# A change to a kernel

A Trainium2 kernel in raw Bass. Each change is traced through the code before it is run; then its result is given, and at the end why.

## The inputs

From the reference program:

~~~python
D_MODEL = 1024
BATCH = 1
SEQ = 512
DEPTH = 1
CHUNK = 64
QUERY_BLOCK = 2 * CHUNK
SB_HEADS = 8
SB_HEAD_DIM = 64
SB_WIDTH = SB_HEADS * SB_HEAD_DIM
CONV_GROUPS = 8
CONV_WIDTH = D_MODEL // 2
CONV_K = 3
N_BRANCHES = 2
IN_WIDTH = 3 * SB_WIDTH + 3 * CONV_WIDTH + N_BRANCHES * D_MODEL
PEER_HEADS = 8
PEER_QUERY_DIM = 256
PEER_HALF = PEER_QUERY_DIM // 2
N_KEYS = 128
N_EXPERTS = N_KEYS * N_KEYS
PEER_TOPK = 16
PEER_TOKEN_BLOCK = 128
RMS_EPS = 1e-6
kernel_name = 'hybrid_stickbreak_shortconv_peer'
_drawn_inputs = setup_inputs
def setup_inputs(seed: int = 0) -> dict:
    key = jax.random.key(seed)
    ks = jax.random.split(key, 16)
    f32 = jnp.float32
    nrm = lambda k, shape, s: jax.random.normal(k, shape, f32) * s
    return {
        'x': nrm(ks[0], (BATCH, SEQ, D_MODEL), 1.0),
        'norm_mix': 1.0 + nrm(ks[1], (DEPTH, D_MODEL), 0.02),
        'w_in': nrm(ks[2], (DEPTH, D_MODEL, IN_WIDTH), D_MODEL ** -0.5),
        'conv_w': nrm(ks[3], (DEPTH, CONV_K, 1, CONV_WIDTH), CONV_K ** -0.5),
        'conv_b': nrm(ks[4], (DEPTH, CONV_WIDTH), 0.01),
        'w_branch_a': nrm(ks[5], (DEPTH, SB_WIDTH, D_MODEL), SB_WIDTH ** -0.5),
        'w_branch_b': nrm(ks[6], (DEPTH, CONV_WIDTH, D_MODEL), CONV_WIDTH ** -0.5),
        'w_out': nrm(ks[7], (DEPTH, D_MODEL, D_MODEL), D_MODEL ** -0.5),
        'norm_ffn': 1.0 + nrm(ks[8], (DEPTH, D_MODEL), 0.02),
        'w_q': nrm(ks[9], (DEPTH, D_MODEL, PEER_HEADS * PEER_QUERY_DIM), D_MODEL ** -0.5),
        'sub_keys': nrm(ks[10], (DEPTH, PEER_HEADS, 2, N_KEYS, PEER_HALF), PEER_HALF ** -0.5),
        'expert_u': nrm(ks[11], (DEPTH, N_EXPERTS, D_MODEL), D_MODEL ** -0.5),
        'expert_v': nrm(ks[12], (DEPTH, N_EXPERTS, D_MODEL), PEER_HEADS ** -0.5),
        'final_norm': 1.0 + nrm(ks[13], (D_MODEL,), 0.02),
    }
def setup_inputs(seed=0):
    import zlib
    import numpy as np
    out = dict(_drawn_inputs(seed))
    spreads = {}
    factors = {'conv_b': 4.98, 'final_norm': 7.535, 'norm_ffn': 2.675}
    for name, (base, spread) in spreads.items():
        noise = np.random.default_rng([zlib.crc32(name.encode()), seed]).standard_normal(out[name].shape)
        drawn = base * np.exp(spread * noise) if base else spread * noise
        out[name] = __import__('jax').numpy.asarray(drawn.astype(out[name].dtype))
    for name, factor in factors.items():
        out[name] = (out[name] * factor).astype(out[name].dtype)
    return out
~~~

## The kernel

This version passes the check below. Parts that the changes do not touch are left out, as marked.

~~~python
from contextlib import ExitStack
import numpy as np
import concourse.bass as bass
from concourse import mybir
F = mybir.dt.float32
R = mybir.dt.float32r
U32 = mybir.dt.uint32
ALU = mybir.AluOpType
ACT = mybir.ActivationFunctionType
X = mybir.AxisListType.X
ds = bass.ds
P = 128
T = 512
D = 1024
NB = T // P
C = D // P
SBW = 512
CW = 512
HEADS = 8
PAIRS = HEADS // 2
HD = 64
CT = CW // P
KEYS = 128
LISTS = 16
TOPK = 16
EPS = 1e-6
NEG = -3.0e38
FAR = -1.0e30
KB = 1024
PRIMED = 1
# ... lines 31 to 34 left out
ROW = {0: 0, 1: 512, 3: 896, 2: 1024}
ZW = 1280
DB = NB - 1
DT = DB * P
SPARSE = NB - 1
SLOTS = HEADS * TOPK
STEPS = KEYS
RING, RING_D = 5, 7
class Map:
    def __init__(self, nc, base):
        self.nc, self.base = nc, base
    def put(self, name, kb, shape, dt=F):
        return self.nc.alloc_sbuf_tensor_at(name, shape, dt, offset=self.base + int(kb * KB))
def mix_program(nc, sem, psum, m, a, acc, sT, const, u_raw, u_in, u_view, score, rank, gain, st):
    ident, iota, tri, ones, causal, gap, vecs = (const[k] for k in (
        "ident", "iota", "tri", "ones", "causal", "gap", "vecs"))
# ... lines 51 to 90 left out
    S = {n: sem(n) for n in (
# ... lines 92 to 109 left out
    with nc.Block() as block:
        @block.sync
        def _(sp_):
# ... lines 113 to 116 left out
            for r0, n, src in ((0, C, a["norm_mix"][0].rearrange("(c p) -> c p", p=P)),
# ... lines 118 to 120 left out
                sp_.dma_start(rows[r0:r0 + n, :], src).then_inc(S["rows_in"], 16)
            sp_.dma_start(gain[:], a["norm_ffn"].broadcast_to([P, D])).then_inc(S["gain_in"], 16)
            def load(slot, r, src):
                sp_.wait_ge(S["rows_in"], 64)
                sp_.wait_ge(w_lo[slot], r + PRIMED)
                n = src.shape[1]
                sp_.dma_start(raw[slot][:, 0:n, :], src).then_inc(raw_in[slot], 16)
# ... lines 128 to 146 left out
            for i in range(2):
                sp_.dma_start(u_raw[i][:].unsqueeze(1), u_view[:, i:i + 1, :]).then_inc(u_in[i], 16)
        @block.gpsimd
        def _(pool):
            nc.gpsimd.memset(ones[:], 1.0)
            nc.gpsimd.memset(zeros[:], 0.0)
            nc.gpsimd.iota(count[:], pattern=[[1, P]], base=0, channel_multiplier=0).then_inc(S["made"], 1)
            pool.wait_ge(S["made"], 1)
            nc.gpsimd.tensor_copy(iota[:], count[:])
            for out_, in_, op, fill, step, per in (
# ... lines 157 to 162 left out
            last.then_inc(S["consts"], 1)
            pool.wait_ge(S["consts"], 1)
            nc.gpsimd.tensor_copy(tri_r[:], tri[:])
            nc.gpsimd.tensor_copy(ones_r[:], ones[:]).then_inc(S["sum_consts"], 1)
            def split(slot, r):
                pool.wait_ge(w_hi[slot], r + 1)
                nc.gpsimd.tensor_tensor(wl[slot][:], raw[slot][:], wh[slot][:].bitcast(F),
                                        ALU.subtract).then_inc(w_lo[slot], 1)
# ... lines 171 to 181 left out
            def chunk(out, slot, hi, lo, i, at, first, last):
                for n, (w, x) in enumerate(((wh, hi), (wh, lo), (wl, hi))):
                    done = nc.tensor.matmul(out, w[slot][:, at, :], x[:, i, :],
                                            start=(first and n == 0), stop=(last and n == 2))
                return done
            def three_pass(out, slot, hi, lo, chunks, w0=0):
                for i in range(chunks):
                    last = chunk(out, slot, hi, lo, i, w0 + i, i == 0, i == chunks - 1)
                return last
            def project(slot, r, hi, lo):
                pe.wait_ge(w_lo[slot], r + 1 + PRIMED)
                pe.wait_ge(taken[slot], r)
                three_pass(pj[slot][:], slot, hi, lo, C).then_inc(tile_done[slot], 1)
# ... lines 195 to 213 left out
            def scores(p, e):
                pe.wait_ge(taken[1], p * 2 + 1)
                if e == 0:
                    pe.wait_ge(S["t_used"], p * 2 + PRIMED)
                else:
                    pe.wait_ge(S["z_copied"], p * 2 + 1)
                h = slice(e * HD, (e + 1) * HD)
                for kb, o in ROW.items():
                    last = nc.tensor.matmul(zt[o // T][:, o % T:o % T + T - kb * P], kT[h, kb * P:(kb + 1) * P],
                                            qT[h, kb * P:], start=True, stop=True)
                last.then_inc(S["z_full"], 1)
            def sums(p, e):
                pe.wait_ge(S["sp_lo"], p * 2 + e + 1)
                pe.wait_ge(S["z_copied"], p * 2 + 2)
                pe.wait_ge(S["t_used"], p * 2 + e + PRIMED)
                for kb, o in ROW.items():
                    for jb in range(kb, NB):
                        for half in (sph, spl):
                            last = nc.tensor.matmul(
                                zt[o // T][:, o % T + (jb - kb) * P:o % T + T - kb * P], (tri_r if jb == kb else ones_r)[:],
                                half[:, e, ROW[jb]:ROW[jb] + T - jb * P], start=(jb == kb and half is sph),
                                stop=(jb == NB - 1 and half is spl))
                last.then_inc(S["t_full"], 1)
            def outputs(p):
                pe.wait_ge(S["av_lo"], p + PRIMED)
                pe.wait_ge(S["v_ready"], p + 1)
                for e in range(2):
                    h = slice(e * HD, (e + 1) * HD)
                    pe.wait_ge(S["att_ready"], p * 2 + e + 1)
                    for kb in range(NB):
                        last = nc.tensor.matmul(av[h, kb * P:], v[:, kb, h], z[:, e, ROW[kb]:ROW[kb] + T - kb * P],
                                                start=(kb == 0), stop=(kb == NB - 1))
                last.then_inc(S["av_full"], 1)
            def transpose_v(p):
                pe.wait_ge(taken[2], p * 2 + 1)
                for b in range(NB):
                    last = nc.tensor.transpose(tp[:, b * P:(b + 1) * P], vT[:, b * P:(b + 1) * P], ident[:])
                last.then_inc(S["vT_full"], 1)
# ... lines 252 to 293 left out
            def transpose_keys(g):
                for q in range(4):
                    last = nc.tensor.transpose(zt[1 + g % 2][:, q * P:(q + 1) * P], key[:, 4 * g + q, :], ident[:])
                last.then_inc(S["key_T"], 1)
            def transpose_out(slot, i):
                pe.wait_ge(taken[slot], i + (L4 + 1))
                pe.wait_ge(S["x_added"], i * 2 + slot + PRIMED)
                for b in range(NB):
                    last = nc.tensor.transpose(tp[:, b * P:(b + 1) * P], ot[slot][:, b * P:(b + 1) * P], ident[:])
                last.then_inc(S["oT_full"], 1)
# ... lines 304 to 326 left out
            def score_list(slot, i):
                pe.wait_ge(taken[slot], i + (L4 + C // 2 + 1))
                pe.wait_ge(S["s_out"], i * 2 + PRIMED)
                at = slice(i * 2 + slot, i * 2 + slot + 1) if isinstance(i, int) else ds(i * 2 + slot, 1)
                for b in range(NB):
                    last = nc.tensor.matmul(zt[slot][:, b * P:(b + 1) * P], ot[slot][:, b * P:(b + 1) * P],
                                            keyT[:, at, :], start=True, stop=True)
                last.then_inc(S["s_full"], 1)
# ... lines 335 to 345 left out
        def _(act):
            def squares(half, columns):
                for b in range(NB):
                    nc.scalar.activation(squared[:, b, columns], acc[:, b, columns], ACT.Square,
                                         accum_out=ss[:, half, b:b + 1]).then_inc(S["sq_done"], 1)
            def normed(first):
                act.wait_ge(S["var_ready"], first + 1)
                nc.scalar.activation(rs, var, ACT.Sqrt).then_inc(S["root_ready"], 1)
                act.wait_ge(S["scales"], first + 1)
                for b in range(NB // 2, NB):
                    nc.scalar.activation(xn[:, b, :], acc[:, b, :], ACT.Copy, scale=rs[:, b:b + 1]).then_inc(S["xn_more"], 1)
            def norm_hi(first, gain):
                for c in range(C):
                    act.wait_ge(S["xT_full"], first + c + 1)
                    nc.scalar.activation(xh[:, c, :], nb_ring[c % 4][:], ACT.Copy,
                                         scale=vecs[:, gain + c:gain + c + 1]).then_inc(S["xT_hi"], 1)
            def copy_scores(p, e):
                act.wait_ge(S["z_full"], p * 2 + e + 1)
                for b, n in enumerate((T, T, ZW - 2 * T)):
                    last = nc.scalar.activation(z[:, e, b * T:b * T + n], zt[b][:, 0:n], ACT.Copy)
                last.then_inc(S["z_copied"], 1)
            def softplus(p, e):
                act.wait_ge(S["abs_done"], p * 2 + e + 1)
                nc.scalar.activation(sp[:, e, :], sp[:, e, :], ACT.Exp, scale=-1.0).then_inc(S["soft_done"], 1)
                act.wait_ge(S["soft_done"], p * 4 + 2 * e + 1)
                nc.scalar.activation(sp[:, e, :], sp[:, e, :], ACT.Ln, bias=1.0).then_inc(S["soft_done"], 1)
            def softplus_hi(p, e):
                act.wait_ge(S["sp_ready"], p * 2 + e + 1)
                nc.scalar.activation(sph[:, e, :], sp[:, e, :], ACT.Copy).then_inc(S["sp_hi"], 1)
            def exps(p, e):
                act.wait_ge(S["arg_ready"], p * 2 + e + 1)
                nc.scalar.activation(z[:, e, :], z[:, e, :], ACT.Exp).then_inc(S["att_ready"], 1)
            def attention_hi(p):
                act.wait_ge(S["av_full"], p + 1)
                nc.scalar.activation(ath[:, ds(p, 1), :] if not isinstance(p, int) else ath[:, p:p + 1, :],
                                     av[:], ACT.Copy).then_inc(S["av_hi"], 1)
            def take(slot, r, out, func=ACT.Copy, scale=1.0):
                act.wait_ge(tile_done[slot], r + 1)
                nc.scalar.activation(out, pj[slot][:], func, scale=scale).then_inc(taken[slot], 1)
            def high(slot, r):
                act.wait_ge(raw_in[slot], r * 16 + 16)
                act.wait_ge(tile_done[slot], r)
                nc.scalar.activation(wh[slot][:], raw[slot][:], ACT.Copy).then_inc(w_hi[slot], 1)
            def both_highs(c):
                act.wait_ge(S["raw_b"], c * 16 + 16)
                high(2, c + (PAIRS + CT))
# ... lines 392 to 401 left out
            def conv_hi(t):
                at = slice(t, t + 1) if isinstance(t, int) else ds(t, 1)
                act.wait_ge(S["cv_y"], t + 1)
                nc.scalar.activation(cvh[:, at, :], cy[:].unsqueeze(1), ACT.Copy).then_inc(S["cv_hi"], 1)
            def pair(p, r, before=None):
                high(2, r)
# ... lines 408 to 433 left out
            def gated(r, c, before=None):
# ... lines 435 to 450 left out
                act.wait_ge(S["mg_sum"], c + 1)
                nc.scalar.activation(mgh[:, at, :], ga[:].unsqueeze(1), ACT.Copy).then_inc(S["mg_hi"], 1)
                act.wait_ge(S["mg_lo"], c + 1)
            gated(R0, 0, before=PAIRS - 1)
            with act.Fori(R0 + 1, L4) as r:
                gated(r, r - R0)
            def take_keys(g):
                act.wait_ge(S["key_T"], g + 1)
                nc.scalar.activation(keyT[:, 4 * g:4 * g + 4, :], zt[1 + g % 2][:], ACT.Copy).then_inc(S["key_ready"], 1)
            take_keys(0)
            take_keys(1)
# ... lines 462 to 480 left out
            def take_query(i, slot):
                act.wait_ge(S["s_full"], i * 2 + PRIMED)
                take(slot, i + (L4 + C // 2), ot[slot][:])
# ... lines 484 to 491 left out
        def _(dve):
            done = [0]
            def chain(ins):
                done[0] += 1
                ins.then_inc(S["vchain"], 1)
                dve.wait_ge(S["vchain"], done[0])
# ... lines 498 to 514 left out
            def norm_lo(first, gain):
                for c in range(C):
                    dve.wait_ge(S["xT_hi"], first + c + 1)
                    nc.vector.scalar_tensor_tensor(xl[:, c, :], nb_ring[c % 4][:], vecs[:, gain + c:gain + c + 1],
                                                   xh[:, c, :].bitcast(F), ALU.mult,
                                                   ALU.subtract).then_inc(S["xT_lo"], 1)
# ... lines 521 to 526 left out
            def take_v(p):
                dve.wait_ge(S["vT_full"], p + 1)
                nc.vector.tensor_copy(v[:], tp[:].rearrange("p (b f) -> p b f", b=NB)).then_inc(S["v_ready"], 1)
            def diagonals(x, e):
                return (x[:, e, 0:2 * T].rearrange("p (b q) -> p b q", b=2)[:, :, 0:P],
                        x[:, e, ROW[3]:ROW[3] + 2 * P].rearrange("p (b q) -> p b q", b=2))
            def wide(mask):
                return mask[:].unsqueeze(1).broadcast_to([P, 2, P])
            def magnitudes(p, e):
                dve.wait_ge(S["z_copied"], p * 2 + e + 1)
                nc.vector.scalar_tensor_tensor(sp[:, e, :], z[:, e, :], -1.0, z[:, e, :], ALU.mult,
                                               ALU.max).then_inc(S["abs_done"], 1)
            def soft(p, e):
                dve.wait_ge(S["soft_done"], p * 4 + 2 * e + 2)
                nc.vector.scalar_tensor_tensor(sp[:, e, :], z[:, e, :], 0.0, sp[:, e, :], ALU.max,
                                               ALU.add).then_inc(S["vmax"], 1)
                dve.wait_ge(S["vmax"], p * 2 + e + 1)
                for part in diagonals(sp, e):
                    last = nc.vector.tensor_tensor(part, part, wide(causal), ALU.mult)
                last.then_inc(S["sp_ready"], 1)
            def soft_lo(p, e):
                dve.wait_ge(S["sp_hi"], p * 2 + e + 1)
                nc.vector.tensor_tensor(spl[:, e, :], sp[:, e, :], sph[:, e, :].bitcast(F), ALU.subtract).then_inc(S["sp_lo"], 1)
            def arguments(p):
                for e in range(2):
                    dve.wait_ge(S["t_full"], p * 2 + e + 1)
                    for b, n in enumerate((T, T, ZW - 2 * T)):
                        last = nc.vector.tensor_tensor(z[:, e, b * T:b * T + n], z[:, e, b * T:b * T + n],
                                                       zt[b][:, 0:n], ALU.subtract)
                    last.then_inc(S["t_used"], 1)
                    dve.wait_ge(S["t_used"], p * 2 + e + 1 + PRIMED)
                    for part in diagonals(z, e):
                        last = nc.vector.scalar_tensor_tensor(part, part, 0.0, wide(gap), ALU.min, ALU.add)
                    last.then_inc(S["arg_ready"], 1)
            def attention_lo(p):
                dve.wait_ge(S["av_hi"], p + 1)
                at = slice(p, p + 1) if isinstance(p, int) else ds(p, 1)
                nc.vector.tensor_tensor(atl[:, at, :], av[:].unsqueeze(1), ath[:, at, :].bitcast(F),
                                        ALU.subtract).then_inc(S["av_lo"], 1)
            wcol = m.put("wcol", 198.5, [P, 4])
            def convolve(t):
                def step(n, ins):
                    ins.then_inc(S["conv"], 1)
                    dve.wait_ge(S["conv"], t * 3 + n)
                cols = vecs[:, 16:32].rearrange("p (k t) -> p k t", k=4)
                at = slice(t, t + 1) if isinstance(t, int) else ds(t, 1)
                nc.vector.tensor_copy(wcol[:].unsqueeze(2), cols[:, :, at]).then_inc(S["wcol"], 1)
                dve.wait_ge(S["wcol"], t + 1)
                dve.wait_ge(taken[1], t * 2 + 2)
# ... lines 576 to 582 left out
                dve.wait_ge(S["cv_hi"], t + 1)
                nc.vector.tensor_tensor(cvl[:, at, :], cy[:].unsqueeze(1), cvh[:, at, :].bitcast(F),
                                        ALU.subtract).then_inc(S["cv_lo"], 1)
            def pair(p, before=None):
                if before is not None:
                    arguments(before)
                    attention_lo(before)
                magnitudes(p, 0)
                take_v(p)
                soft(p, 0)
                magnitudes(p, 1)
                soft_lo(p, 0)
                soft(p, 1)
                soft_lo(p, 1)
                convolve(p)
# ... lines 598 to 602 left out
            with dve.Fori(0, C) as c:
# ... lines 604 to 607 left out
                dve.wait_ge(taken[2], c + (PAIRS + CT + 1))
                nc.vector.tensor_tensor(ga[:], ga[:], gb[:], ALU.add).then_inc(S["mg_sum"], 1)
                dve.wait_ge(S["mg_hi"], c + 1)
                nc.vector.tensor_tensor(mgl[:, ds(c, 1), :], ga[:].unsqueeze(1), mgh[:, ds(c, 1), :].bitcast(F),
                                        ALU.subtract).then_inc(S["mg_lo"], 1)
            with dve.Fori(0, C) as c:
                dve.wait_ge(S["oT_full"], c + 1 + PRIMED)
                part = acc[:, :, ds(c * P, P)]
                nc.vector.tensor_tensor(part, part, tp[:].rearrange("p (b f) -> p b f", b=NB),
                                        ALU.add).then_inc(S["x_added"], 1)
            normed(1)
            norm_lo(C, C)
            for h in range(HEADS):
                for slot in range(2):
                    dve.wait_ge(S["s_full"], h * 2 + slot + 1 + PRIMED)
                    nc.vector.tensor_copy(score[:, :, h * 2 + slot:h * 2 + slot + 1, :],
                                          zt[slot][:].rearrange("p (b o k) -> p b o k", b=NB, o=1)).then_inc(S["s_out"], 1)
                    if h:
                        if slot == 0:
                            dve.wait_ge(S["s_out"], h * 2 + PRIMED)
                        for k in range(6 * slot, 6 * slot + 6):
                            rank(dve, h - 1, k)
            dve.wait_ge(S["s_out"], LISTS + PRIMED)
            dve.wait_ge(S["gain_in"], 16)
def rank_stage(nc, sem, m, score):
    left = m.put("left", 168, [P, 2, 2, KEYS])
    cand = m.put("cand", 170, [P, 2, TOPK, TOPK])
    cleft = m.put("cleft", 172, [P, 2, TOPK, TOPK])
    top = m.put("top", 174, [P, 2, 2, TOPK])
    pos = m.put("pos", 174.25, [P, 2, TOPK], U32)
    best = m.put("best", 175, [P, 2, HEADS, TOPK])
    picks = m.put("picks", 176, [P, 2, HEADS, 4, TOPK], U32)
    ranked = sem("ranked")
    EACH = 33
    best8, rest8 = slice(0, 8), slice(8, 16)
    flat_c, flat_l = (t[:].rearrange("p u x y -> p u (x y)") for t in (cand, cleft))
    def rank(dve, g, k):
        if g < HEADS:
            of = [(SPARSE, g, 0), (0, g, 1)]
            both_best, both_picks = best[:, :, g, :], picks[:, :, g, :, :]
        else:
            b, h = 1 + (g - HEADS) // PAIRS, 2 * ((g - HEADS) % PAIRS)
            of = [(b, h, b - 1), (b, h + 1, b - 1)]
            both_best, both_picks = best[:, b - 1, h:h + 2, :], picks[:, b - 1, h:h + 2, :, :]
        v, n0 = nc.vector, EACH * g
        parts = [(i, q, score[:, b, 2 * h + q, :], picks[:, s, h, 2 + q, :]) for i, (b, h, s) in enumerate(of) for q in range(2)]
        bests = [best[:, s, h, :] for b, h, s in of]
        if k == 0:
            for i, q, row, _ in parts:
                v.max(top[:, i, q, best8], row).then_inc(ranked, 1)
        elif k == 1:
            dve.wait_ge(ranked, n0 + 4)
            for i, q, row, place in parts:
                v.max_index(place[:, best8], top[:, i, q, best8], row).then_inc(ranked, 1)
        elif k == 2:
            for i, q, row, _ in parts:
                v.match_replace(left[:, i, q, :], top[:, i, q, best8], row, NEG).then_inc(ranked, 1)
        elif k == 3:
            dve.wait_ge(ranked, n0 + 12)
            for i, q, _, _ in parts:
                v.max(top[:, i, q, rest8], left[:, i, q, :]).then_inc(ranked, 1)
        elif k == 4:
            dve.wait_ge(ranked, n0 + 16)
            for i, q, _, place in parts:
                v.max_index(place[:, rest8], top[:, i, q, rest8], left[:, i, q, :]).then_inc(ranked, 1)
        elif k == 5:
            v.tensor_tensor(cand[:], top[:, :, 0, :].unsqueeze(3).broadcast_to([P, 2, TOPK, TOPK]),
                            top[:, :, 1, :].unsqueeze(2).broadcast_to([P, 2, TOPK, TOPK]), ALU.add).then_inc(ranked, 1)
        elif k == 6:
            dve.wait_ge(ranked, n0 + 21)
            for i in range(2):
                v.max(bests[i][:, best8], flat_c[:, i, :]).then_inc(ranked, 1)
        elif k == 7:
            dve.wait_ge(ranked, n0 + 23)
            for i in range(2):
                v.match_replace(flat_l[:, i, :], bests[i][:, best8], flat_c[:, i, :], NEG).then_inc(ranked, 1)
        elif k == 8:
            for i in range(2):
                v.max_index(pos[:, i, best8], bests[i][:, best8], flat_c[:, i, :]).then_inc(ranked, 1)
        elif k == 9:
            dve.wait_ge(ranked, n0 + 25)
            for i in range(2):
                v.max(bests[i][:, rest8], flat_l[:, i, :]).then_inc(ranked, 1)
        elif k == 10:
            dve.wait_ge(ranked, n0 + 29)
            for i in range(2):
                v.max_index(pos[:, i, rest8], bests[i][:, rest8], flat_l[:, i, :]).then_inc(ranked, 1)
        elif k == 11:
            dve.wait_ge(ranked, n0 + 31)
            v.tensor_single_scalar(both_picks[:, :, 0, :], pos[:], 4, ALU.logical_shift_right).then_inc(ranked, 1)
            v.tensor_single_scalar(both_picks[:, :, 1, :], pos[:], TOPK - 1, ALU.bitwise_and).then_inc(ranked, 1)
    return rank, ranked, EACH, best, picks
G4 = 4
ROUNDS = KEYS // G4 // 2
FIRST, EVERY = 12, 36
EACH_BLOCK = P // 8
BATCHES = DT // 8
def hot_step(k):
    return FIRST + EVERY * (k // EACH_BLOCK) + 2 * (k % EACH_BLOCK) + 2
HOT = {hot_step(k): k for k in range(BATCHES)}
SPREAD = {hot_step(k) + 2 + h: 2 * k + h for k in range(BATCHES) for h in range(2)}
GATHER = {hot_step(k) + 3 + h: 2 * k + h for k in range(BATCHES) for h in range(2)}
SEND = {hot_step(4 * q + 3) + 4: q for q in range(BATCHES // 4)}
KEYED = {SPARSE: (3, 4, 5, 6), 0: (7, 8, 9, 10)}
GATED_IN = {4: (SPARSE, 0)}
EXPS = {7: (SPARSE, 0)}
GATED_OUT = {8: SPARSE, 11: 0}
# ... lines 715 to 720 left out
KEY_STEP = {n: (b, p) for b, steps in KEYED.items() for p, n in enumerate(steps)}
def rows_of(n):
    t = (n - FIRST - 2) % EVERY
    if n < 11 or n in KEY_STEP:
        return 0
    if n in HOT or n in GATED_OUT or n in (FIRST + 1, FIRST + EVERY + 1):
        return 1
    if FIRST + 2 <= n < FIRST + 2 + EVERY + 24 and t < 24:
        return t % 4 // 3
    return 2
def rows_done(n):
    if n < 128:
        return min(SLOTS, sum(rows_of(i) for i in range(n + 1)))
    return SLOTS + (n - 127) * SLOTS // (2 * ROUNDS)
def ring_plan():
    plan, users = [], {}
    for x in range(2 * SLOTS):
        k = x % RING if x < SLOTS else (x - SLOTS) % RING_D
        before = users.setdefault(k, [])
        plan.append((k, before[-1] + 1 if before else 0, len(before) + 1))
        before.append(x)
    return plan
PLAN = ring_plan()
def experts_program(nc, sem, psum, m, a, acc, sT, const, score, rank_of, gain, st, hd, gd, raw, u_in, u_view, out):
    rank, ranked, EACH, best, picks = rank_of
    ident, iota = const["ident"], const["iota"]
    xh, xl = sT
    uh = [m.put(f"uh{i}", 84 + 4 * i, [P, C, P], R) for i in range(2)]
    ul = [m.put(f"ul{i}", 92 + 4 * i, [P, C, P], R) for i in range(2)]
    hb = [m.put(f"hb{i}", 108 + 1.5 * i, [P, DT]) for i in range(2)]
    grid = m.put("grid", 112, [P, KEYS, 32])
    parts = [m.put(f"parts{i}", 128 + 4 * i, [P, 4, 2, KEYS]) for i in range(2)]
    hot = [m.put(f"hot{i}", 144 + 12 * i, [P, 8, 3, KEYS], R) for i in range(2)]
    sel = m.put("sel", 52, [P, 2, 3, HEADS * TOPK])
    total = m.put("total", 55, [P, 2, HEADS])
    eq = m.put("eq", 76, [P, HEADS * TOPK // 2, TOPK])
    selT = m.put("selT", 180, [P, 2, DT])
    gate_hi = m.put("gate_hi", 183, [P, DT], R)
    gate_lo = m.put("gate_lo", 184.5, [P, DT])
    x3 = m.put("x3", 16, [P, C, T])[:, :, DT:T]
    acc3 = acc[:, SPARSE, :].rearrange("p (c f) -> p c f", c=C)
    index = m.put("index", 111, [P, SLOTS], U32)
    weight = m.put("weight", 111.5, [P, SLOTS])
    dots = m.put("dots", 186, [P, SLOTS])
    gate3 = m.put("gate3", 186.5, [P, SLOTS])
    ring = [m.put(f"ring{i}", kb, [P, D]) for i, kb in enumerate((187.75, 191.75, 195.75, 199.75, 203.75, 104, 180))]
    v_raw = [m.put(f"v_raw{i}", 52 + 16 * i, [P, G4, D]) for i in range(2)]
    vh = [m.put(f"vh{i}", kb, [P, G4, D], R) for i, kb in enumerate((112, 84))]
    vl = [m.put(f"vl{i}", kb, [P, G4, D], R) for i, kb in enumerate((128, 16))]
    dh = [m.put(f"dh{i}", kb, [P, G4, DT]) for i, kb in enumerate((144, 168))]
    dg = [m.put(f"dg{i}", kb, [P, DT // 32, G4, 32]) for i, kb in enumerate((150, 174))]
    wh = [m.put(f"dwh{i}", kb, [P, G4, DT], R) for i, kb in enumerate((156, 32))]
    wl = [m.put(f"dwl{i}", kb, [P, G4, DT], R) for i, kb in enumerate((162, 38))]
    fnorm = m.put("fnorm", 100, [P, D])
    fst = m.put("fst", 44, [P, 4, NB])
    ss, var, rs, tmp = (fst[:, i, :] for i in range(4))
    utp = psum[:, 0:2 * T], psum[:, 6 * T:8 * T]
    zb = [psum[:, (4 + i) * T:(5 + i) * T] for i in range(2)]
    gp = psum[:, 2 * T:4 * T]
    sums = [psum[:, i * T:(i + 1) * T] for i in range(2 * DB)]
    ut_full, ut_hi, ut_lo, u_mm, h_done, h_out, hot_ready, hot_hi, hot_lo, g_full = (
        [sem(f"{n}{i}") for i in range(2)] for n in (
            "ut_full", "ut_hi", "ut_lo", "u_mm", "h_done", "h_out", "hot_ready", "hot_hi", "hot_lo", "g_full"))
    S = {n: sem(n) for n in (
        "eq_hot eq_key found index_ready exp_in exp_out gate_norm sel_ready selT_full selT_in gate_split hot_eq "
        "g_evac g_sum g_out x3_ready row_used dot_act weighed").split()}
    row_in = [sem(f"row_in{i}") for i in range(RING_D)]
    v_in, dg_in, dh_in, v_hi, v_lo, w_f, w_hi, w_lo, mm_done = (
        [sem(f"d_{n}{i}") for i in range(2)] for n in ("v_in", "g_in", "h_in", "v_hi", "v_lo", "w_f", "w_hi", "w_lo", "mm_done"))
    Z = {n: sem("d_" + n) for n in "fn_in sum_full sq root vchain normed out var added".split()}
    hv = hd.rearrange("i (r s) t -> i r s t", s=2)
    uv = u_view.rearrange("i (r s) d -> i r s d", s=4)
    vv = a["expert_v"][0].rearrange("(i r j) d -> i r (j d)", r=KEYS // G4, j=G4)
    hg = hd.rearrange("i (r j) t -> i r (j t)", j=G4)
    gv = gd.rearrange("b i (r x) -> i b r x", x=G4 * 32)
    HALF = STEPS // 2
    ORDER = {SPARSE: 0, 0: 1, 1: 2, 2: 3}
    with nc.Block() as block:
        @block.sync
        def _(sp_):
            for free in (*ut_full, *u_mm, *h_done, *g_full, S["g_evac"], S["g_sum"], *v_lo, *w_lo):
                sp_.sem_inc(free, PRIMED)
            for free in (*h_out, S["g_out"]):
                sp_.sem_inc(free, PRIMED * 16)
            def load(r, buffers=range(4)):
                for s in buffers:
                    sp_.wait_ge(ut_full[s % 2], r * 2 + s // 2)
                    sp_.dma_start(raw[s][:].unsqueeze(1), uv[:, ds(r, 1), s, :]).then_inc(u_in[s], 16)
            def load_rows(s, at):
                sp_.dma_start(v_raw[s][:].rearrange("p j d -> p (j d)").unsqueeze(1), vv[:, at, :]).then_inc(v_in[s], 16)
            def load_acts(s, at):
                sp_.dma_start(dh[s][:].rearrange("p j t -> p (j t)").unsqueeze(1), hg[:, at, :]).then_inc(dh_in[s], 16)
            def load_gates(s, at):
                sp_.dma_start(dg[s][:].rearrange("p b j n -> p b (j n)"),
                              gv[:, :, at, :].rearrange("p b o x -> p b (o x)")).then_inc(dg_in[s], 16)
            load(0, range(2, 4))
            with sp_.Fori(1, 24) as r:
                load(r)
            sp_.wait_ge(S["selT_full"], DB)
            load_rows(0, slice(0, 1))
            with sp_.Fori(24, 27) as r:
                load(r)
            load_rows(1, slice(1, 2))
            with sp_.Fori(27, STEPS // 4) as r:
                load(r)
            sp_.wait_ge(S["g_out"], (DT // 32 + PRIMED) * 16)
            for s in range(2):
                load_acts(s, slice(s, s + 1))
                load_gates(s, slice(s, s + 1))
            for s in range(2):
                sp_.wait_ge(ut_full[s], HALF + PRIMED)
            sp_.dma_start(fnorm[:], a["final_norm"].unsqueeze(0).broadcast_to([P, D])).then_inc(Z["fn_in"], 16)
            for s in range(2):
                sp_.wait_ge(h_out[s], (HALF + PRIMED) * 16)
# ... lines 835 to 846 left out
        def _(pe):
            def transposes(n, q=0):
                s = n % 2
                pe.wait_ge(u_in[n % 4], q * 16 + (n // 4 * 16 + 16))
                pe.wait_ge(ut_lo[s], q * 2 + n // 2)
                for c in range(C):
                    last = nc.tensor.transpose(utp[s][:, c * P:(c + 1) * P], raw[n % 4][:, c * P:(c + 1) * P], ident[:])
                last.then_inc(ut_full[s], 1)
            def products(n, q=0):
                s = n % 2
                pe.wait_ge(ut_lo[s], q * 2 + (n // 2 + 1))
                pe.wait_ge(h_done[s], q * 2 + (n // 2 + PRIMED))
                for c in range(C):
                    for i, (w, x) in enumerate(((uh, xh), (uh, xl), (ul, xh))):
                        last = nc.tensor.matmul(zb[s][:, 0:DT], w[s][:, c, :], x[:, c, 0:DT],
                                                start=(c == 0 and i == 0), stop=(c == C - 1 and i == 2))
                last.then_inc(u_mm[s], 1)
            def step(n, q=0):
                transposes(n + 1, q)
                products(n, q)
            def turn(b):
                pe.wait_ge(S["sel_ready"], b + 1)
                pe.wait_ge(S["g_evac"], b * (P // 4) + PRIMED)
                for n, bank in enumerate((gp[:, 0:P], gp[:, P:2 * P], gp[:, T:T + P])):
                    last = nc.tensor.transpose(bank, sel[:, ORDER[b] % 2, n, :], ident[:])
                last.then_inc(S["selT_full"], 1)
            def spread(x, q=0):
                s, half = x // 2 % 2, x % 2
                if half == 0:
                    pe.wait_ge(hot_ready[s], q + (x // 4 + 1))
                    pe.wait_ge(hot_hi[s], q + (x // 4 + 1))
                    pe.wait_ge(hot_lo[s], q + (x // 4 + 1))
                pe.wait_ge(S["g_evac"], q * 4 + (x + PRIMED))
                for n in range(4):
                    at = 4 * half + n
                    last = nc.tensor.matmul(gp[:, n * 2 * P:(n + 1) * 2 * P], hot[s][:, at, 0, :],
                                            hot[s][:, at, 1:3, :].rearrange("p g k -> p (g k)"), start=True, stop=True)
                last.then_inc(g_full[s], 1)
            transposes(0)
# ... lines 886 to 925 left out
            down(1, ROUNDS - 1, final=True)
        @block.scalar
        def _(act):
            def high(n):
                s, r = n % 2, n // 2
                act.wait_ge(ut_full[s], r + 1 + PRIMED)
                act.wait_ge(u_mm[s], r + PRIMED)
                nc.scalar.activation(uh[s][:].rearrange("p c f -> p (c f)"), utp[s], ACT.Copy).then_inc(ut_hi[s], 1)
            def gelu(n):
                s, r = n % 2, n // 2
                act.wait_ge(u_mm[s], r + 1 + PRIMED)
                act.wait_ge(h_out[s], r * 16 + PRIMED * 16)
                nc.scalar.activation(hb[s][:], zb[s][:, 0:DT], ACT.Gelu).then_inc(h_done[s], 1)
                act.wait_ge(h_done[s], r + 1 + PRIMED)
                act.dma_start(hv[:, r:r + 1, s, :], hb[s][:].unsqueeze(1)).then_inc(h_out[s], 16)
            def exps(*blocks):
                nc.scalar.preload_act_table_set("exp_and_others")
                for b in blocks:
                    gates = sel[:, ORDER[b] % 2, 2, :]
                    act.wait_ge(S["exp_in"], ORDER[b] + 1)
                    nc.scalar.activation(gates, gates, ACT.Exp).then_inc(S["exp_out"], 1)
                nc.scalar.preload_act_table_set("gelu_and_others")
            def keep(b):
                act.wait_ge(S["selT_full"], b + 1)
                nc.scalar.activation(selT[:, :, b * P:(b + 1) * P], gp[:, 0:2 * P].rearrange("p (q t) -> p q t", q=2),
                                     ACT.Copy).then_inc(S["selT_in"], 1)
            def hi(k):
                s = k % 2
                act.wait_ge(S["hot_eq"], k + 1)
                for n in range(8):
                    t = 8 * k + n
                    last = nc.scalar.activation(hot[s][:, n, 1, :], hot[s][:, n, 2, :].bitcast(F), ACT.Copy,
                                                scale=gate_hi[:, t:t + 1].bitcast(F))
                last.then_inc(hot_hi[s], 1)
            def evac(x):
                k, half = x // 2, x % 2
                act.wait_ge(g_full[k % 2], k // 2 * 2 + half + 1 + PRIMED)
                if x >= 2:
                    act.wait_ge(S["g_sum"], x - 1 + PRIMED)
                nc.scalar.activation(parts[half][:].rearrange("p n g k -> p (n g k)"), gp, ACT.Copy).then_inc(S["g_evac"], 1)
            def send(q):
                act.wait_ge(S["g_sum"], 8 * q + 8 + PRIMED)
                act.dma_start(gd[:, :, :].rearrange("b p x -> p b x")[:, q:q + 1, :],
                              grid[:].rearrange("p j n -> p (j n)").unsqueeze(1)).then_inc(S["g_out"], 16)
            def rows_hi(s, r):
                act.wait_ge(v_in[s], r * 16 + 16)
                nc.scalar.activation(vh[s][:], v_raw[s][:], ACT.Copy).then_inc(v_hi[s], 1)
            def weights_hi(s, r):
                act.wait_ge(w_f[s], r + 1)
                nc.scalar.activation(wh[s][:], dh[s][:], ACT.Copy).then_inc(w_hi[s], 1)
            high(0)
            for n in range(STEPS):
                if n + 1 < STEPS:
                    high(n + 1)
                if n in SEND:
                    send(SEND[n])
# ... lines 982 to 990 left out
                if n == STEPS - 4:
                    act.wait_ge(S["g_out"], (DT // 32 + PRIMED) * 16)
                    rows_hi(0, 0)
                if n == STEPS - 2:
# ... lines 995 to 1004 left out
            def norm(n, b):
                nc.scalar.activation(psum[:, 6 * T:8 * T], acc[:, b, :], ACT.Square, accum_out=ss[:, b:b + 1]).then_inc(Z["sq"], 1)
                act.wait_ge(Z["var"], n + 1)
                nc.scalar.activation(rs[:, b:b + 1], var[:, b:b + 1], ACT.Sqrt).then_inc(Z["root"], 1)
            nc.scalar.preload_act_table_set("sqrt_and_others")
            act.wait_ge(S["row_used"], 2 * SLOTS)
            norm(0, SPARSE)
            for b in range(DB):
                act.wait_ge(Z["added"], 2 * b + 2)
                norm(b + 1, b)
        @block.gpsimd
        def _(pool):
            tables = a["expert_u"][0], a["expert_v"][0]
            def fetch(x):
                k, used, _ = PLAN[x]
                if used:
                    pool.wait_ge(S["row_used"], used)
                if k == 5:
                    pool.wait_ge(ut_full[1], HALF + PRIMED)
                nc.gpsimd.indirect_dma_start(
                    out=ring[k][:], out_offset=None, in_=tables[x // SLOTS],
                    in_offset=bass.IndirectOffsetOnAxis(ap=index[:, x % SLOTS:x % SLOTS + 1], axis=0),
                ).then_inc(row_in[k], 16)
            def lo(k):
                s = k % 2
                pool.wait_ge(hot_hi[s], k // 2 + 1)
                low_ = hot[s][:, :, 2, :]
                nc.gpsimd.tensor_tensor(low_, low_.bitcast(F), gate_lo[:, 8 * k:8 * k + 8].unsqueeze(2).broadcast_to([P, 8, KEYS]),
                                        ALU.mult).then_inc(hot_lo[s], 1)
            def gather(x):
                n0 = x % 8 * 4
                pool.wait_ge(S["g_evac"], x + 1 + PRIMED)
                if x % 8 == 0 and x:
                    pool.wait_ge(S["g_out"], (x // 8 + PRIMED) * 16)
                nc.gpsimd.tensor_tensor(grid[:, :, n0:n0 + 4].rearrange("p k n -> p n k"), parts[x % 2][:, :, 0, :],
                                        parts[x % 2][:, :, 1, :], ALU.add).then_inc(S["g_sum"], 1)
            for n in range(STEPS):
                if n == 7:
                    pool.wait_ge(S["index_ready"], 1)
                    for x in range(RING):
                        fetch(x)
                elif n > 7:
                    for x in range(RING + rows_done(n - 2), RING + rows_done(n - 1)):
                        fetch(x)
                if n in GATHER:
                    gather(GATHER[n])
                if n in HOT:
                    lo(HOT[n])
            for x in range(RING + rows_done(126), 2 * SLOTS):
                fetch(x)
        @block.vector
        def _(dve):
            def low(n):
                s, r = n % 2, n // 2
                dve.wait_ge(ut_hi[s], r + 1)
                nc.vector.tensor_tensor(ul[s][:].rearrange("p c f -> p (c f)"), utp[s],
                                        uh[s][:].rearrange("p c f -> p (c f)").bitcast(F), ALU.subtract).then_inc(ut_lo[s], 1)
            def keys(b, p):
                half, q, nth = slice(p // 2 * 4, p // 2 * 4 + 4), p % 2, ORDER[b] * 4 + p
                of = picks[:, 0 if b == SPARSE or b == 1 else 1, half, :, :]
                view = eq[:].rearrange("p (h k) x -> p h k x", h=HEADS // 2)
                all_ = [P, HEADS // 2, TOPK, TOPK]
                if p == 0:
                    dve.wait_ge(ranked, EACH * {SPARSE: 8, 0: 8, 1: 12, 2: 16}[b])
                if nth:
                    dve.wait_ge(S["found"], nth)
                nc.vector.tensor_tensor(view, of[:, :, q, :].unsqueeze(3).broadcast_to(all_),
                                        iota[:, 0:TOPK].unsqueeze(1).unsqueeze(1).broadcast_to(all_),
                                        ALU.is_equal).then_inc(S["eq_hot"], 1)
                dve.wait_ge(S["eq_hot"], nth + 1)
                nc.vector.tensor_tensor(view, view, of[:, :, 2 + q, :].unsqueeze(2).broadcast_to(all_),
                                        ALU.mult).then_inc(S["eq_key"], 1)
                dve.wait_ge(S["eq_key"], nth + 1)
                nc.vector.tensor_reduce(sel[:, ORDER[b] % 2, q, p // 2 * 64:p // 2 * 64 + 64], eq[:], X,
                                        ALU.add).then_inc(S["found"], 1)
            def address():
                dve.wait_ge(S["found"], 4)
                nc.vector.scalar_tensor_tensor(index[:], sel[:, 0, 0, :], float(KEYS), sel[:, 0, 1, :], ALU.mult,
                                               ALU.add).then_inc(S["index_ready"], 1)
            def gate_in(b):
                gates = sel[:, ORDER[b] % 2, 2, :].rearrange("p (h k) -> p h k", h=HEADS)
                of = best[:, 0 if b == SPARSE or b == 1 else 1]
                nc.vector.tensor_tensor(gates, of, of[:, :, 0:1].broadcast_to([P, HEADS, TOPK]), ALU.subtract).then_inc(S["exp_in"], 1)
            def gate_out(b):
                n = ORDER[b]
                gates = sel[:, n % 2, 2, :].rearrange("p (h k) -> p h k", h=HEADS)
                dve.wait_ge(S["exp_out"], n + 1)
                nc.vector.tensor_reduce(total[:, 0, :], gates, X, ALU.add).then_inc(S["gate_norm"], 1)
                dve.wait_ge(S["gate_norm"], 2 * n + 1)
                nc.vector.reciprocal(total[:, 1, :], total[:, 0, :]).then_inc(S["gate_norm"], 1)
                dve.wait_ge(S["gate_norm"], 2 * n + 2)
                to = gate3[:].rearrange("p (h k) -> p h k", h=HEADS) if b == SPARSE else gates
                scaled = nc.vector.tensor_tensor(to, gates, total[:, 1, :].unsqueeze(2).broadcast_to([P, HEADS, TOPK]), ALU.mult)
                if b != SPARSE:
                    dve.wait_ge(S["found"], 4 * n + 4)
                    scaled.then_inc(S["sel_ready"], 1)
                else:
                    scaled.then_inc(S["weighed"], 1)
            def split_gates(b):
                cols = slice(b * P, (b + 1) * P)
                dve.wait_ge(S["selT_full"], b + 1)
                nc.vector.tensor_copy(gate_hi[:, cols], gp[:, T:T + P]).then_inc(S["gate_split"], 1)
                dve.wait_ge(S["gate_split"], 2 * b + 1)
                nc.vector.tensor_tensor(gate_lo[:, cols], gp[:, T:T + P], gate_hi[:, cols].bitcast(F), ALU.subtract).then_inc(S["gate_split"], 1)
                dve.wait_ge(S["gate_split"], 2 * b + 2)
                dve.wait_ge(S["selT_in"], b + 1)
            def one_hots(k):
                s, cols = k % 2, slice(8 * k, 8 * k + 8)
                keys_ = iota[:].unsqueeze(1).broadcast_to([P, 8, KEYS])
                dve.wait_ge(g_full[s], k // 2 * 2 + PRIMED)
                nc.vector.tensor_tensor(hot[s][:, :, 2, :], selT[:, 1, cols].unsqueeze(2).broadcast_to([P, 8, KEYS]), keys_,
                                        ALU.is_equal).then_inc(S["hot_eq"], 1)
                nc.vector.tensor_tensor(hot[s][:, :, 0, :], selT[:, 0, cols].unsqueeze(2).broadcast_to([P, 8, KEYS]), keys_,
                                        ALU.is_equal).then_inc(hot_ready[s], 1)
            def row(x):
                slot, _, uses = PLAN[x]
                at = ring[slot][:].rearrange("p (c f) -> p c f", c=C)
                k = x % SLOTS
                dve.wait_ge(row_in[slot], uses * 16)
                if x < SLOTS:
                    nc.vector.scalar_tensor_tensor(at, at, 1.0, x3, ALU.mult, ALU.mult,
                                                   accum_out=dots[:, k:k + 1]).then_inc(S["row_used"], 1)
                else:
                    if x > SLOTS:
                        dve.wait_ge(S["row_used"], x)
                    nc.vector.scalar_tensor_tensor(acc3, at, weight[:, k:k + 1], acc3, ALU.mult, ALU.add).then_inc(S["row_used"], 1)
            def rows_lo(s, r):
                dve.wait_ge(v_hi[s], r + 1)
                nc.vector.tensor_tensor(vl[s][:], v_raw[s][:], vh[s][:].bitcast(F), ALU.subtract).then_inc(v_lo[s], 1)
            def weights_lo(s, r):
                dve.wait_ge(w_hi[s], r + 1)
                nc.vector.tensor_tensor(wl[s][:], dh[s][:], wh[s][:].bitcast(F), ALU.subtract).then_inc(w_lo[s], 1)
            def weights(s, r):
                dve.wait_ge(dh_in[s], r * 16 + 16)
                dve.wait_ge(dg_in[s], r * 16 + 16)
                w = dh[s][:].rearrange("p j (b n) -> p j b n", n=32)
                nc.vector.tensor_tensor(w, w, dg[s][:].rearrange("p b j n -> p j b n"), ALU.mult).then_inc(w_f[s], 1)
            for n in range(STEPS):
                low(n)
                if n < 3:
                    for k in range(4 * n, 4 * n + 4):
                        rank(dve, HEADS - 1, k)
                elif n == 3:
                    nc.vector.scalar_tensor_tensor(x3, acc3, st[:, 3, SPARSE:SPARSE + 1], gain[:].rearrange("p (c f) -> p c f", c=C),
# ... lines 1149 to 1189 left out
            def chain(ins):
                done[0] += 1
                ins.then_inc(Z["vchain"], 1)
                dve.wait_ge(Z["vchain"], done[0])
# ... lines 1194 to 1215 left out
def layer(nc, a, out):
    ctx = ExitStack()
    with ctx:
        def sem(name):
            return ctx.enter_context(nc.semaphore(name))
        psum = ctx.enter_context(nc.psum_tensor("psum", [P, 8 * T], F))
# ... lines 1222 to 1225 left out
        const = {n: m.put(n, 48 + i / 2, [P, P])
                 for i, n in enumerate(("ident", "iota", "tri", "ones", "causal", "gap"))}
        const["vecs"] = m.put("vecs", 51, [P, 32])
        score = m.put("score", 52, [P, NB, LISTS, KEYS])
        st = m.put("st", 198, [P, 5, NB])
        gain = m.put("gain", 203.75, [P, D])
        hd = nc.dram_tensor("expert_act", (P, KEYS, DT), F).ap()
        gd = nc.dram_tensor("expert_gate", (DT // 32, P, KEYS * 32), F).ap()
        u_raw = [m.put(f"u_raw{i}", kb, [P, D]) for i, kb in enumerate((100, 104, 136, 140))]
        u_in = [sem(f"u_in{i}") for i in range(4)]
        u_view = a["expert_u"][0].rearrange("(i j) d -> i j d", j=KEYS)
        rank_of = rank_stage(nc, sem, m, score)
        mix_program(nc, sem, banks, m, a, acc, sT, const, u_raw, u_in, u_view, score, rank_of[0], gain, st)
        experts_program(nc, sem, psum, m, a, acc, sT, const, score, rank_of, gain, st, hd, gd, u_raw, u_in, u_view, out)
_INS = ["x", "norm_mix", "w_in", "conv_w", "conv_b", "w_branch_a", "w_branch_b", "w_out", "norm_ffn", "w_q",
        "sub_keys", "expert_u", "expert_v", "final_norm"]
def kernel(**inputs):
# ... lines 1243 to 1246 left out
    for name in _INS:
        x = np.ascontiguousarray(inputs[name])
        arrays[f"in_{name}"] = x
        a[name] = nc.dram_tensor(f"in_{name}", x.shape, mybir.dt.from_np(x.dtype), kind="ExternalInput").ap()
    out = nc.dram_tensor("out_0", (1, T, D), F, kind="ExternalOutput").ap()
# ... lines 1252 to 1255 left out
~~~

## The check

Each version is built for the chip and then run in the instruction-level simulator with its race detector on. The run must end, and the outputs must be finite and agree with the reference within bounds. A version can fail by a data race, a semaphore race, a deadlock, NaN or inf, wrong values, a read of memory that it has not written, or a refusal by the build. The simulator fills memory that was never written with NaN and refuses most reads of bytes that still belong to an earlier tile.

## Change 1, to the kernel above

~~~diff
--- before.py
+++ after.py
@@ -629,6 +629,7 @@
                             rank(dve, h - 1, k)
             dve.wait_ge(S["s_out"], LISTS + PRIMED)
             dve.wait_ge(S["gain_in"], 16)
+BF = mybir.dt.bfloat16
 def rank_stage(nc, sem, m, score):
     left = m.put("left", 168, [P, 2, 2, KEYS])
     cand = m.put("cand", 170, [P, 2, TOPK, TOPK])
@@ -751,10 +752,13 @@
     grid = m.put("grid", 112, [P, KEYS, 32])
     parts = [m.put(f"parts{i}", 128 + 4 * i, [P, 4, 2, KEYS]) for i in range(2)]
     hot = [m.put(f"hot{i}", 144 + 12 * i, [P, 8, 3, KEYS], R) for i in range(2)]
+    at_j = [m.put(f"at_j{i}", 56 + 2 * i, [P, KEYS, 8], BF) for i in range(2)]
+    count8 = m.put("count8", 49, [P, KEYS, 8], BF)
+    selJ = m.put("selJ", 187, [P, DT], BF)
     sel = m.put("sel", 52, [P, 2, 3, HEADS * TOPK])
     total = m.put("total", 55, [P, 2, HEADS])
     eq = m.put("eq", 76, [P, HEADS * TOPK // 2, TOPK])
-    selT = m.put("selT", 180, [P, 2, DT])
+    selT = m.put("selT", 180, [P, DT])
     gate_hi = m.put("gate_hi", 183, [P, DT], R)
     gate_lo = m.put("gate_lo", 184.5, [P, DT])
     x3 = m.put("x3", 16, [P, C, T])[:, :, DT:T]
@@ -782,7 +786,7 @@
         [sem(f"{n}{i}") for i in range(2)] for n in (
             "ut_full", "ut_hi", "ut_lo", "u_mm", "h_done", "h_out", "hot_ready", "hot_hi", "hot_lo", "g_full"))
     S = {n: sem(n) for n in (
-        "eq_hot eq_key found index_ready exp_in exp_out gate_norm sel_ready selT_full selT_in gate_split hot_eq "
+        "count8 eq_hot eq_key found index_ready exp_in exp_out gate_norm sel_ready selT_full selT_in gate_split hot_eq "
         "g_evac g_sum g_out x3_ready row_used dot_act weighed").split()}
     row_in = [sem(f"row_in{i}") for i in range(RING_D)]
     v_in, dg_in, dh_in, v_hi, v_lo, w_f, w_hi, w_lo, mm_done = (
@@ -947,14 +951,14 @@
                 nc.scalar.preload_act_table_set("gelu_and_others")
             def keep(b):
                 act.wait_ge(S["selT_full"], b + 1)
-                nc.scalar.activation(selT[:, :, b * P:(b + 1) * P], gp[:, 0:2 * P].rearrange("p (q t) -> p q t", q=2),
-                                     ACT.Copy).then_inc(S["selT_in"], 1)
+                nc.scalar.activation(selT[:, b * P:(b + 1) * P], gp[:, 0:P], ACT.Copy)
+                nc.scalar.activation(selJ[:, b * P:(b + 1) * P], gp[:, P:2 * P], ACT.Copy).then_inc(S["selT_in"], 1)
             def hi(k):
                 s = k % 2
                 act.wait_ge(S["hot_eq"], k + 1)
                 for n in range(8):
                     t = 8 * k + n
-                    last = nc.scalar.activation(hot[s][:, n, 1, :], hot[s][:, n, 2, :].bitcast(F), ACT.Copy,
+                    last = nc.scalar.activation(hot[s][:, n, 1, :], at_j[s][:, :, n], ACT.Copy,
                                                 scale=gate_hi[:, t:t + 1].bitcast(F))
                 last.then_inc(hot_hi[s], 1)
             def evac(x):
@@ -1027,9 +1031,9 @@
                 ).then_inc(row_in[k], 16)
             def lo(k):
                 s = k % 2
-                pool.wait_ge(hot_hi[s], k // 2 + 1)
-                low_ = hot[s][:, :, 2, :]
-                nc.gpsimd.tensor_tensor(low_, low_.bitcast(F), gate_lo[:, 8 * k:8 * k + 8].unsqueeze(2).broadcast_to([P, 8, KEYS]),
+                pool.wait_ge(S["hot_eq"], k + 1)
+                nc.gpsimd.tensor_tensor(hot[s][:, :, 2, :], at_j[s][:].rearrange("p k n -> p n k"),
+                                        gate_lo[:, 8 * k:8 * k + 8].unsqueeze(2).broadcast_to([P, 8, KEYS]),
                                         ALU.mult).then_inc(hot_lo[s], 1)
             def gather(x):
                 n0 = x % 8 * 4
@@ -1038,6 +1042,8 @@
                     pool.wait_ge(S["g_out"], (x // 8 + PRIMED) * 16)
                 nc.gpsimd.tensor_tensor(grid[:, :, n0:n0 + 4].rearrange("p k n -> p n k"), parts[x % 2][:, :, 0, :],
                                         parts[x % 2][:, :, 1, :], ALU.add).then_inc(S["g_sum"], 1)
+            pool.wait_ge(ranked, EACH * HEADS)
+            nc.gpsimd.tensor_copy(count8[:], iota[:].unsqueeze(2).broadcast_to([P, KEYS, 8])).then_inc(S["count8"], 1)
             for n in range(STEPS):
                 if n == 7:
                     pool.wait_ge(S["index_ready"], 1)
@@ -1111,10 +1117,15 @@
             def one_hots(k):
                 s, cols = k % 2, slice(8 * k, 8 * k + 8)
                 keys_ = iota[:].unsqueeze(1).broadcast_to([P, 8, KEYS])
+                if k == 0:
+                    dve.wait_ge(S["count8"], 1)
+                if k >= 2:
+                    dve.wait_ge(hot_hi[s], k // 2)
+                    dve.wait_ge(hot_lo[s], k // 2)
+                nc.vector.tensor_tensor(at_j[s][:], selJ[:, cols].unsqueeze(1).broadcast_to([P, KEYS, 8]), count8[:],
+                                        ALU.is_equal).then_inc(S["hot_eq"], 1)
                 dve.wait_ge(g_full[s], k // 2 * 2 + PRIMED)
-                nc.vector.tensor_tensor(hot[s][:, :, 2, :], selT[:, 1, cols].unsqueeze(2).broadcast_to([P, 8, KEYS]), keys_,
-                                        ALU.is_equal).then_inc(S["hot_eq"], 1)
-                nc.vector.tensor_tensor(hot[s][:, :, 0, :], selT[:, 0, cols].unsqueeze(2).broadcast_to([P, 8, KEYS]), keys_,
+                nc.vector.tensor_tensor(hot[s][:, :, 0, :], selT[:, cols].unsqueeze(2).broadcast_to([P, 8, KEYS]), keys_,
                                         ALU.is_equal).then_inc(hot_ready[s], 1)
             def row(x):
                 slot, _, uses = PLAN[x]
~~~

### Trace

**Step 1. The diff in order.**
- Hunk 1 adds `BF = mybir.dt.bfloat16` at module level.
- Hunk 2 adds `at_j[0..1]` at 56 and 58, `count8` at 49 and `selJ` at 187, and shrinks `selT` to `[P, DT]`.
- Hunk 3 adds the semaphore `count8`.
- Hunk 4: `keep` makes two ACT copies out of `gp`. `hi` reads `at_j[s][:, :, n]` instead of `hot[s][:, n, 2, :]`.
- Hunk 5: `lo` waits on `hot_eq` instead of `hot_hi[s]` and reads `at_j`.
- Hunk 6: the pool waits for `ranked` and writes `count8` once.
- Hunk 7: `one_hots` writes `at_j`, with waits on `count8`, `hot_hi` and `hot_lo`, and signals `hot_eq` before the `g_full` wait.

**Step 2. `BF`.** `experts_program` uses the name only when called, after the module has been loaded. Closed.

**Step 3. Bytes of `count8` and `selJ`.** `count8` is 128*8*2 = 2048 bytes, covering 49 to 51. The constants sit at `48 + i / 2`: ident 48, iota 48.5, tri 49, ones 49.5, causal 50, gap 50.5, and vecs at 51. So tri, ones, causal and gap are overwritten, while ident, iota and vecs survive. The experts program takes only `ident, iota = const["ident"], const["iota"]`, so the four lost tiles have no printed reader there.
`selJ` is 384*2 = 768 bytes, covering 187 to 187.75. `gate3` ends at 187 and `ring0` starts at 187.75. It fits exactly.

**Step 4. `selT`.** Now 1536 bytes at 180 to 181.5. Its readers are `selT[:, cols]` in `one_hots`, and its writer is `keep`. `ring[6]` also covers 180 to 184, but that overlap existed with the larger `selT`, and `fetch` with `k == 5` (x = 133) waits `ut_full[1]` at HALF + PRIMED before x = 134 uses slot 6. The pool has by then run every `gather`, whose `g_evac` waits follow the spreads that consume the one-hots. Closed.

**Step 5. `keep`.** Two ACT copies, with `selT_in` raised on the second. The ScalarE queue is strict FIFO, and the increment sits on the later engine instruction, as in `copy_scores`. `split_gates` makes DVE wait for `selT_in`. Indices 0 to 127 are exact in bf16.

**Step 6. Is the `count8` write ordered?** The pool waits `ranked` at 33*8 = 264. The counts in `rank` are 4+4+4+4+4+1+2+2+2+2+2+2 = 33, and head 7, the last of heads 0 to 7, finishes in DVE steps 0 to 2. Nothing in those ranks waits for the pool's experts work, so there is no cycle. DVE reads `count8` only after `dve.wait_ge(S["count8"], 1)` at k = 0; later k follow on the same engine. Closed.

**Step 7. Does the early `hot_eq` let `hot` be overwritten too soon?** `hot_eq` now precedes the `g_full` wait, so ACT and the pool could write planes 1 and 2 of `hot[s]` while PE reads k-2. Take k = 2, hot step 18. The spreads of k = 0 are at 16 and 17, and gathers x = 0, 1 at 17 and 18. In the pool loop `gather(GATHER[n])` precedes `lo(HOT[n])`; at n = 18, `gather(1)` waits `g_evac` at 3, which ACT raises after `g_full`. So `lo(2)` is ordered. For ACT, the placement of `evac` relative to `hi` is among the left-out lines, and nothing is claimed from it.

**Step 8. Is `at_j` reused safely between batches?** At k = 2, DVE waits `hot_hi[0]` and `hot_lo[0]` at 1. At k = 3 the other slot likewise. At k = 46, both at 23. Each is exactly the count after batch k-2, so both readers have finished. Closed.

**Step 9. Operands.** `at_j[s][:]` is `[P, 128, 8]` bf16 in SBUF, compared with a broadcast of `selJ` and `count8` of the same shape. `lo` multiplies a rearranged `at_j` view `[P, 8, 128]` with fp32 `gate_lo` into `hot`, all in SBUF, so the pool does not touch PSUM. No legality fault appears.

**Step 10. Who else owns 56 to 60?** `at_j[0]` is 2048 bytes at 56 to 58, `at_j[1]` at 58 to 60. `sel` ends at 55 and `total` lies at 55 plus 64 bytes. `eq` is 76 to 80. `score` is four 8 KiB blocks from 52: block 0 covers 52 to 60. Its last reads are head 7's `match_replace` at k = 2, DVE step 0, while `one_hots(0)` is tied to step 14. Ranks for g >= 8 read blocks 1 and 2, above 60. Those uses close.
`v_raw[0]` is `m.put` at 52 with `[P, G4, D]`: 4*1024*4 = 16 KiB, covering 52 to 68. It contains both `at_j` tiles. Its position is unchanged in the diff.

**Step 11. When is `v_raw[0]` loaded?** On the sync queue:
`with sp_.Fori(1, 24) as r: load(r)`, preceded by `load(0, range(2, 4))`, then `sp_.wait_ge(S["selT_full"], DB)`, then `load_rows(0, slice(0, 1))`.
The last load, r = 23 with s = 3, waits `ut_full[1]` at 46 + 1 = 47. With the primed 1, that means 46 odd transposes, so `transposes(91)`. `selT_full` reaches 3 when `turn(2)` has run, and its result feeds columns 256 to 383, which are batches k = 32 to 47. So the DMA may start near step 91 or 92.
`hot_step(32)` = 12 + 72 + 0 + 2 = 86, `hot_step(35)` = 92 and `hot_step(47)` = 86 + 30 = 116. About a dozen batches remain: DVE writes `at_j`, and ACT and the pool read it.

**Step 12. Does any wait hold them apart?** The sync queue waits on `ut_full` and `selT_full` only. Neither depends on `hot_eq`, `hot_hi[s]` or `hot_lo[s]` of batches up to 47. In the other direction, `one_hots` waits for `count8`, `hot_hi`, `hot_lo` and `g_full`, never for `v_in[0]`. ACT waits `v_in[0]` in `rows_hi(0, 0)` at step 124, after the last hot step. The wait `selT_full >= DB` was enough to free `sel`, since the final turn is its last reader, but it says nothing about `at_j`.

**Step 13. Consequence.** The DMA write over 56 to 60 overlaps DVE writes and ACT and pool reads with no ordering. Values would also suffer: one-hots replaced by expert rows, or vice versa in `v_raw[0]` for round 0. The detector meets the unordered accesses before any output comparison.

**Step 14. Weighing.** The `v_raw[0]` against `at_j` conflict exists on every schedule, since no chain of waits connects the accesses. Wrong values would be secondary. The ACT side of step 7 stays unproven. The forecast is a data race in SBUF between `load_rows(0, ...)` and the late one-hot batches.

Verdict before the run: it fails with a data race (chance of passing: 4 in 100).

### Result

The version failed with a data race.

~~~text
RaceCondition: Single-core race (core 0)
WRITE(v_raw0_2452) without proper synchronization with prior op READ(at_j0_2430) which is Activation instruction #871, but this WRITE is only synchronized with Activation instructions through #865. The current op is SDMA packets on HWDGE queue of SP (qSPDynamicHW) engines 0,1,2,3,4,5,6,7,8,9,10,11,12,13,14,15 (#186 on engine 0).
Prior Instruction I-5901 : ACT Activation wait:S[hot_eq]>=35 out=[dt.float32r@hot0_2428_set+128:[[3072, 128], [1, 128]]] in=[dt.bfloat16@at_j0_2430_set:[[1024, 128], [8, 128]], 0, dt.float32@gate_hi_2438_set+272:[[384, 128], [1, 1]], 0] func=ActivationFunctionType.Copy 
Current Instruction I-2528 :  SP DMACopy wait:S[selT_full]>=3 out=[dt.float32@v_raw0_2452_set:[[4096, 128], [1, 4096]]] in=[dt.float32@in_expert_v_set:[[131072, 128], [1, 4096]]] queue=qSPDynamicHW mode=Copy oob_is_err=True cce_op=AluOpType.bypass single_packet=False ant_dge_precooked=True  update:S[d_v_in0]+=16
~~~

## Trying a fix

Steps 11 and 12 found this: the `v_raw0` load waits only for `S[selT_full]>=3`, while `hi(34)`, at `S[hot_eq]>=35`, reads `at_j0` as Activation #871; the write is synchronized only through #865. The load must follow batch 47, behind the existing `g_out` wait.

~~~diff
--- before.py
+++ after.py
@@ -822,5 +822,4 @@
                 load(r)
             sp_.wait_ge(S["selT_full"], DB)
-            load_rows(0, slice(0, 1))
             with sp_.Fori(24, 27) as r:
                 load(r)
@@ -829,4 +828,5 @@
                 load(r)
             sp_.wait_ge(S["g_out"], (DT // 32 + PRIMED) * 16)
+            load_rows(0, slice(0, 1))
             for s in range(2):
                 load_acts(s, slice(s, s + 1))
~~~

`g_out` at 208 follows all 96 gathers, hence every spread and its `hot_hi` and `hot_lo` waits, so both `at_j` readers are finished. The risk is a cycle: ACT needs `v_in[0]` at step 124, but it waits for the same `g_out` first, and the last raw load needs only `transposes(123)`, which `high(125)` already implies. `v_raw1` holds no `at_j` bytes. The unprinted `evac` order remains a small risk. Chance of passing: 89 in 100.

The patched version passed the check.

The pass confirms the placement of the load; the patched version was not run on a chip. It cures the fault. It gives up the round 0 prefetch into `v_raw0` during the late hot steps, and `g_out` also waits for the gate stores. Waits on `hot_hi` and `hot_lo` at 24, after the last raw load, would be another mend.

"waits only for" is false: the load at r = 23 also holds it, by `ut_full[1]` at 47.

## Why change 1 failed

The rule comes from the code and the message: a DMA's gates must cover every earlier tenant of the bytes it writes that compute engines use in the same Block. Its two gates freed the old ones of 52 to 68 KiB, not the new tiles, used up to step 116. Before the change the second key one-hot stood in `hot[s][:, :, 2, :]`, at 144 to 168.

A chip would be harmed too (not run): late one-hots land in expert rows that `rows_hi(0, 0)` reads only at step 124.

The trace in hindsight. The forecast was right, by the right cause; steps 10 to 12 decided it.

Step 12 is false in "Neither depends on `hot_eq`, `hot_hi[s]` or `hot_lo[s]` of batches up to 47". `transposes(91)` waits `ut_lo[1]` at 45, thus `low(89)`, which DVE issues after `one_hots(33)` of step 88. That call itself waited on `hot_hi[1]` and `hot_lo[1]` for batch 31. `selT_full` at 3 depends on them as well: `turn(2)` waits `g_evac` at 65, thus the spreads up to batch 31, which waited on `hot_hi` and `hot_lo`. Early batches are therefore ordered, late ones are not. Step 14's "no chain of waits connects the accesses" is false for the same reason, and holds only for the late batches.

The place of `turn(2)`, and that of `one_hots` and `hi` within their loops, rest on left-out lines; `HOT` gives the steps used here. The pass of the patched version shows no race on the ACT side of step 7, but its order still cannot be read from the printed lines, because the placing of `evac` is left out.

To carry over. When a change puts a new tile at a fixed address, list every tile over those bytes, later prefetch targets included, and check that the prefetch DMA's waits cover the new tile's last use on every engine, as well as the old tenants'.
